# A change to a kernel

A Trainium2 kernel in raw Bass. Each change is traced through the code before it is run; then its result is given, and at the end why.

## The inputs

From the reference program:

~~~python
D_MODEL = 1024
BATCH = 1
SEQ = 512
DEPTH = 1
A_HEADS = 8
A_HEAD_DIM = 64
A_WIDTH = A_HEADS * A_HEAD_DIM
IDX_HEADS = 8
IDX_DIM = 32
TOPK_MAX = 256
DSA_BLOCK = 64
S5_WIDTH = 512
S5_GROUP = 16
S5_GROUPS = S5_WIDTH // S5_GROUP
S5_STATE = 64
DT_MIN = 0.001
DT_MAX = 0.1
GLA_HEADS = 4
GLA_DK = 64
GLA_DV = 128
GLA_QK = GLA_HEADS * GLA_DK
GLA_VW = GLA_HEADS * GLA_DV
GLA_RANK = 16
GLA_TAU = 16.0
GLA_CHUNK = 64
N_BRANCH = 3
BRANCH_WIDTH = 512
D_FF = 2816
CONV_W = 3
EPS = 1e-6
IN_SPLITS = (A_WIDTH, A_WIDTH, A_WIDTH,
             IDX_HEADS * IDX_DIM, IDX_DIM, IDX_HEADS,
             S5_WIDTH,
             GLA_QK, GLA_QK, GLA_VW, GLA_VW,
             GLA_RANK,
             N_BRANCH * D_MODEL)
D_IN = sum(IN_SPLITS)
kernel_name = 'hybrid_gated_dsa_s5_gla_trunk'
~~~

The reference program's inputs, by name, type and shape:

~~~text
x: float32 [1, 512, 1024]
c: float32 [1, 1024]
mix_mod_w: float32 [1, 1024, 3072]
mix_mod_b: float32 [1, 3072]
mix_pre_g: float32 [1, 1024]
mix_post_g: float32 [1, 1024]
w_in: float32 [1, 1024, 6968]
s5_lam_re: float32 [1, 32, 64]
s5_lam_im: float32 [1, 32, 64]
s5_log_dt: float32 [1, 32]
s5_b_re: float32 [1, 32, 64, 16]
s5_b_im: float32 [1, 32, 64, 16]
s5_c_re: float32 [1, 32, 16, 64]
s5_c_im: float32 [1, 32, 16, 64]
s5_d: float32 [1, 512]
s5_w_glu: float32 [1, 512, 1024]
gla_w_gate: float32 [1, 16, 256]
gla_b_gate: float32 [1, 256]
gla_norm_g: float32 [1, 4, 128]
w_branch: float32 [1, 3, 512, 1024]
w_out: float32 [1, 1024, 1024]
ffn_mod_w: float32 [1, 1024, 3072]
ffn_mod_b: float32 [1, 3072]
ffn_pre_g: float32 [1, 1024]
ffn_post_g: float32 [1, 1024]
ffn_w_up: float32 [1, 1024, 5632]
ffn_conv_w: float32 [1, 3, 5632]
ffn_conv_b: float32 [1, 5632]
ffn_w_down: float32 [1, 2816, 1024]
~~~

## The kernel

This version passes the check below. Parts that the changes do not touch are left out, as marked.

~~~python
from contextlib import ExitStack
import math
import concourse.bass as bass
from concourse import mybir
F32 = mybir.dt.float32
F32R = mybir.dt.float32r
U32 = mybir.dt.uint32
ALU = mybir.AluOpType
ACT = mybir.ActivationFunctionType
AX = mybir.AxisListType
P = 128
T = 512
D = 1024
NT = T // P
NK = D // P
HA, DH = 8, 64
HI, DI = 8, 32
TOPK = min(256, T // 4)
BW = 512
NB = BW // P
NBR = 3
SG, SP_, SN = 32, 16, 64
GP = SG // 2
L = P // SP_
NM = T // L
GH, GDK, GDV, GC = 4, 64, 128, 64
NC = T // GC
RANK = 16
TAU = 16.0
FF = 2816
NF = FF // P
EPS = 1e-6
BIG = 1.0e30
TAKEN = -3.4e38
NEVER = -3.3e38
C_AQ, C_AK, C_AV, C_IQ, C_IK, C_IW = 0, 512, 1024, 1536, 1792, 1824
C_U, C_GQ, C_GK, C_GV, C_GR, C_LR, C_GL = 1832, 2344, 2600, 2856, 3368, 3880, 3896
V_MB, V_PRE, V_POST, V_C, V_SD, V_GB, V_GN, V_FMB, V_FPRE, V_FPOST = 0, 24, 32, 40, 48, 52, 54, 58, 82, 90
V_CW, V_CB, V_LR, V_LI, V_N = 98, 230, 274, 290, 306
RING = 3
SW = 256
def count_up(parts):
    at, n = {}, 0
    for name, uses in parts:
        at[name] = n
        n += uses
    return at
SLAB = count_up([("mod", 8), ("iq", 1), ("u", 2), ("q", 2), ("k", 2), ("v", 2), ("gq", 1), ("gk", 1),
                 ("gv", 2), ("gr", 2), ("glu", 2), ("merge", 24), ("out", 4), ("up", 22), ("down", 11), ("end", 0)])
PARTS = ((0, 0), (0, 1), (1, 0))
ACC = count_up([("x", NK), ("iq", 2), ("ik", 1), ("lr", 1), ("iw", 1), ("u", 4), ("q", 4), ("k", 4), ("v", 4),
                ("gq", 2), ("gk", 2), ("gv", 4), ("gr", 4), ("glu", 8), ("merge", 48), ("out", 8), ("up", 44),
                ("down", 4), ("xo", 8)])
SIDE = count_up([("vec", 1), ("mod", 1), ("ctr", 2), ("dots", 24), ("w1", 8), ("lag", 2), ("shift", 8), ("state", 4),
                 ("y", 4), ("z", 2), ("att", 64), ("ya", 4), ("kt", 2), ("kv", 4), ("gatt", 4),
                 ("o", 4), ("ot", 4), ("fmod", 12), ("modg", 1), ("down", 3)])
SLOW = count_up([("rms0", 1), ("pv", 4), ("rms1", 1), ("rms2", 1), ("down", 1), ("rms3", 1)])
def s_use(i):
    return SIDE["att"] + max(2 * i - 1, 0)
def pt_use(i):
    return SIDE["att"] + min(2 * i + 2, 2 * NT * HA - 1)
DOWN_ORDER = (7, 0, 1, 2, 3, 4, 5, 6)
class Steps:
    def __init__(self, eng, sem):
        self.eng, self.sem, self.n = eng, sem, 0
    def do(self, ins):
        ins.then_inc(self.sem, 1)
        self.n += 1
    def settle(self):
        self.eng.wait_ge(self.sem, self.n)
def trunk_kernel(nc, x, c, mix_mod_w, mix_mod_b, mix_pre_g, mix_post_g, w_in, s5_lam_re, s5_lam_im, s5_log_dt,
# ... lines 72 to 75 left out
    with ctx:
        def sb(name, shape, dt=F32):
            return ctx.enter_context(nc.sbuf_tensor(name, shape, dt))
        def sem(name):
            return ctx.enter_context(nc.semaphore(name))
        def sems(name, n):
            return [sem(f"{name}{i}") for i in range(n)]
        with ExitStack() as early:
            def region(stack, name, shape, dt=F32):
                return stack.enter_context(nc.sbuf_tensor(name, shape, dt))
# ... lines 86 to 99 left out
        h_lo = sb("h_lo", [P, NK, T], F32R)
# ... lines 101 to 110 left out
        h_hi = sb("h_hi", [P, NK, T], F32R)
        ys_hi = (ys_hi0, ys_hi1, ys_hi2)
        ff_lo = ys_lo[:, 2].rearrange("p (s a) t -> p s (a t)", s=2)
        a_w1, a_w2, a_u, a_ub, a_q = (arena[:, 0:4096], arena[:, 4096:6144], arena[:, 6144:8192],
                                      arena[:, 8192:10240], arena[:, 10240:12288])
        vT = sb("vT", [P, V_N])
        ident = sb("ident", [P, P])
# ... lines 118 to 138 left out
        bank = [ctx.enter_context(nc.psum_tensor(f"bank{i}", [P, 512], F32)) for i in range(8)]
        x_keep = nc.dram_tensor("x_keep", (P, NK, T), F32).ap()
        u_dram = nc.dram_tensor("u_dram", (SG, SP_, L, NM), F32).ap()
        y_dram = nc.dram_tensor("y_dram", (SG, SP_, L, NM), F32).ap()
        def tiles(region, n):
            return region.rearrange("p (a t) -> p a t", a=n)
# ... lines 145 to 150 left out
        rb = a_wk[:, 1024:1536]
# ... lines 152 to 164 left out
        yback = tiles(a_ph, NB)
# ... lines 166 to 181 left out
        merged, x1 = tiles(a_w1, NK), a_w1t[:, 0:4096].rearrange("p (k t) -> p k t", k=NK)
        msig, mtmp = tiles(a_wk[:, 0:1024], 2), a_wk[:, 1024:1536]
        yT = ys[:, 0:2].rearrange("p b a t -> p (b a) t")
        ff = tiles(arena[:, 0:NF * T], NF)
        cb, gl = tiles(a_k, 4), tiles(a_v[:, 0:1024], 2)
        xo = arena[:, 0:NT * D].rearrange("p (t d) -> p t d", t=NT)
# ... lines 188 to 194 left out
        h2_top, h2_ready = sem("h2_top"), sem("h2_ready")
# ... lines 196 to 200 left out
        acc_out = sems("acc_out", 4)
        side_done = sem("side_done")
        side_out = sems("side_out", 3)
        slow_done = sem("slow_done")
        slow_out = sem("slow_out")
        vstep, astep, gstep = sem("vstep"), sem("astep"), sem("gstep")
        x_in, vec_in, c_in, b_in, dt_in, small_in = (sem(n) for n in (
            "x_in", "vec_in", "c_in", "b_in", "dt_in", "small_in"))
        x_kept, x_back, u_store, ub_in, y_store, y_in, out_st = (sem(n) for n in (
            "x_kept", "x_back", "u_store", "ub_in", "y_store", "y_in", "out_st"))
        consts = sem("consts")
        sq_used = sem("sq_used")
        rms_root, rinv = sem("rms_root"), sem("rinv")
        sq_ready = sem("sq_ready")
        c_sig, c_silu = sem("c_sig"), sem("c_silu")
        mod_ready = sem("mod_ready")
        hx, h_ready = sem("hx"), sem("h_ready")
        dt_exp, s5_ang, s5_trig, s5_pow = sem("dt_exp"), sem("s5_ang"), sem("s5_trig"), sem("s5_pow")
        s5_tables, w2_ready = sem("s5_tables"), sem("w2_ready")
        score_mul = sem("score_mul")
        score_masked = sem("score_masked")
        mask0_ready, mask_ready = sem("mask0_ready"), sem("mask_ready")
        state_ready = sem("state_ready")
        yd_ready, g_ready = sem("yd_ready"), sem("g_ready")
# ... lines 225 to 232 left out
        x1_ready, x2_ready = sem("x1_ready"), sem("x2_ready")
        taps = sem("taps")
        conv_0, conv_1, gelu_out, ff_ready = sem("conv_0"), sem("conv_1"), sem("gelu_out"), sem("ff_ready")
        def acc(n):
            return bank[n % 4]
        def side(n):
            return bank[4 + n % 3]
        slow = bank[7]
        def acc_read(eng, n):
            eng.wait_ge(acc_done, n + 1)
        def acc_copied(eng, n):
            eng.wait_ge(acc_out[n % 4], n // 4 + 1)
        def side_read(eng, n):
            eng.wait_ge(side_done, n + 1)
        def side_copied(eng, n):
            eng.wait_ge(side_out[n % 3], n // 3 + 1)
        def slow_read(eng, n):
            eng.wait_ge(slow_done, n + 1)
        def slow_copied(eng, n):
            eng.wait_ge(slow_out, n + 1)
        def down_bank(m):
            if m < 4:
                return acc(ACC["down"] + m)
            return side(SIDE["down"] + m - 4) if m < 7 else slow
        def slab_k(s, cols=SW):
            return ring[:, s % RING, :].rearrange("p (k n) -> p k n", n=cols)
        def rows(w):
            return w.rearrange("(k p) n -> p k n", p=P)
        def split_no(s):
            return s - SLAB["merge"]
        block = ctx.enter_context(nc.Block())
        def o_part(b):
            return og[:, 2 * (b // 2):2 * (b // 2) + 2, :].rearrange("p t (h d e) -> p t d h e", h=2, d=2)[:, :, b % 2]
        @block.sync
        def _(sp):
            def load(s, view, src):
                if s >= RING:
                    sp.wait_ge(slab_used, s - RING + 1)
                sp.dma_start(view, src).then_inc(slab_in[s % RING], 16)
            def slabs(name, w, col, n):
                for j in range(n):
                    load(SLAB[name] + j, slab_k(SLAB[name] + j), rows(w[:, col + SW * j:col + SW * j + SW]))
            def half_slabs(name, w, col):
                for j in range(2):
                    load(SLAB[name] + j, slab_k(SLAB[name] + j, BW), rows(w[BW * j:BW * j + BW, col:col + BW]))
            win = w_in[0]
            slabs("mod", mix_mod_w[0], 0, 8)
            slabs("iq", win, C_IQ, 1)
            slabs("u", win, C_U, 2)
            slabs("q", win, C_AQ, 2)
            slabs("k", win, C_AK, 2)
            half_slabs("v", win, C_AV)
            slabs("gq", win, C_GQ, 1)
            slabs("gk", win, C_GK, 1)
            half_slabs("gv", win, C_GV)
            slabs("gr", win, C_GR, 2)
            for j in range(2):
                load(SLAB["glu"] + j, slab_k(SLAB["glu"] + j, BW), rows(s5_w_glu[0][:, BW * j:BW * j + BW]))
            for n in range(SIDE["o"], SIDE["o"] + 4):
                side_read(sp, n)
            sp.sem_inc(fmod_used, 1)
            with sp.Fori(1, 3) as it:
                for step in range(6):
                    jj, i = step // NBR, step % NBR
                    for m, (w, kt, col) in enumerate(((win, NK, C_GL + D * i), (w_branch[0, i], NB, 0))):
                        s = SLAB["merge"] + 2 * step + m
                        sp.wait_ge(slab_used, it * 12 + (s - RING + 1 - 12))
                        sp.dma_start(slab_k(s)[:, 0:kt, :], rows(w[:, bass.ds(it * (2 * SW) + (col + SW * (jj - 2)), SW)])
                                     ).then_inc(slab_in[s % RING], 16)
                    sp.wait_ge(fmod_used, it * 6 + (step - 5))
                    sp.dma_start(fmod_slab[:, :, :], rows(ffn_mod_w[0][:, bass.ds(it * (6 * SW) + SW * (step - 6), SW)])
                                 ).then_inc(fmod_in, 16)
            slabs("out", w_out[0], 0, 4)
            up = ffn_w_up[0]
            with sp.Fori(0, 3) as it:
                for m in range(6):
                    s, half, pair = SLAB["up"] + m, m % 2, m // 2
                    at = sp.snap(it * (3 * SW) + (FF * half + SW * pair))
                    free = sp.snap(it * 6 + (s - RING + 1))
                    sp.wait_ge(slab_used, free)
                    sp.dma_start(slab_k(s), rows(up[:, bass.ds(at, SW)])).then_inc(slab_in[s % RING], 16)
            for m in range(18, 22):
                s, col = SLAB["up"] + m, FF * (m % 2) + SW * (m // 2)
                load(s, slab_k(s), rows(up[:, col:col + SW]))
            for j in range(NF // 2):
                s = SLAB["down"] + j
                load(s, slab_k(s, D), rows(ffn_w_down[0][2 * P * j:2 * P * j + 2 * P, :]))
            for tt in range(NT):
                for half in range(2):
                    acc_copied(sp, ACC["xo"] + 2 * tt + half)
                sp.dma_start(out[0, P * tt:P * tt + P, :], xo[:, tt, :]).then_inc(out_st, 16)
            sp.wait_ge(out_st, 16 * NT)
        @block.gpsimd
        def _(pool):
            st = Steps(pool, gstep)
            st.do(pool.memset(ident[:, :], 0.0))
            st.do(pool.memset(wide[:, :], 0.0))
            st.do(pool.memset(chunkmask[:, :], 1.0))
            pool.memset(mean[:, :], 1.0 / D).then_inc(consts, 1)
            st.settle()
            for m, width in ((ident, P), (wide, (L - 1) * SP_ + P)):
# ... lines 334 to 346 left out
            for at, col, n in ((4 * DI, C_IW, HI), (4 * DI + HI, C_LR, RANK), *((DI * r, C_IK, DI) for r in range(4))):
                pool.dma_start(wsmall[:, :, at:at + n], small[:, :, col:col + n]).then_inc(small_in, 16)
            pool.dma_start(wgate[:, :], gla_w_gate[0]).then_inc(small_in, 16)
            for k in range(NK - 4, NK):
# ... lines 351 to 429 left out
        def _(act):
            st = Steps(act, astep)
            def copy(dst, src, signal, scale=1.0):
                act.activation(dst, src, ACT.Copy, scale=scale).then_inc(signal, 1)
            def acc_copy(n, dst, src=None, scale=1.0):
                acc_read(act, n)
                copy(dst, acc(n)[:, :] if src is None else src, acc_out[n % 4], scale)
            def side_copy(n, dst, src=None, scale=1.0):
                side_read(act, n)
                copy(dst, side(n)[:, :] if src is None else src, side_out[n % 3], scale)
            def squares(k, src, norm, signal):
                if k >= 2:
                    act.wait_ge(sq_used, (NK - 1) * norm + k - 1)
                act.activation(sq[:, k % 2], src, ACT.Square).then_inc(signal, 1)
            def root(name):
                slow_copied(act, SLOW[name])
                act.activation(rb, rb, ACT.Sqrt).then_inc(rms_root, 1)
# ... lines 447 to 529 left out
                side_copy(n, toep[:, :, j, :].rearrange("p (g d) q -> p d g q", d=2),
                          side(n)[:, :].rearrange("p (d g q) -> p d g q", d=2, g=GP))
            act.wait_ge(state_ready, 1)
            for b in range(4):
                side_copy(SIDE["y"] + b, yblk.rearrange("p (g d) m -> p d g m", d=2)[:, b % 2, 8 * (b // 2):8 * (b // 2) + 8],
                          side(SIDE["y"] + b)[:, :].rearrange("p (g m) -> p g m", g=8))
            for name, dst, n in (("gq", gq, 2), ("gk", gk, 2), ("gv", gv, 4)):
                for a in range(n):
                    acc_copy(ACC[name] + a, dst[:, a])
            for a in range(GH):
                acc_read(act, ACC["gr"] + a)
                act.activation(sr[:, a], acc(ACC["gr"] + a)[:, :], ACT.Sigmoid).then_inc(r_sig, 1)
            for a in range(2):
                n = SIDE["z"] + a
                side_read(act, n)
                act.activation(e1[:, a], side(n)[:, :], ACT.Abs, bias=vT[:, V_GB + a:V_GB + a + 1]).then_inc(f_abs, 1)
            act.wait_ge(f_abs, 2)
            act.activation(e1, e1, ACT.Exp, scale=-1.0).then_inc(f_exp, 1)
            act.wait_ge(f_exp, 1)
            act.activation(e1, e1, ACT.Ln, bias=1.0).then_inc(f_exp, 1)
            for a in range(NB):
                act.wait_ge(yd_ready, a + 1)
                act.activation(yback[:, a], yback[:, a], ACT.Gelu_apprx_tanh).then_inc(g_ready, 1)
            for a in range(NB):
                n = ACC["glu"] + 2 * a + 1
                acc_read(act, n)
                if a >= 2:
                    acc_copied(act, n - 5)
                act.activation(msig[:, a % 2], acc(n)[:, :], ACT.Sigmoid).then_inc(acc_out[n % 4], 1)
            acc_copied(act, ACC["glu"] + 6)
            act.wait_ge(f_cum, 2)
            act.activation(e1, cum, ACT.Exp, scale=1.0 / TAU).then_inc(g_dec, 1)
# ... lines 562 to 590 left out
            act.activation(stat[:, 16:32], stat[:, 16:32], ACT.Sqrt).then_inc(o_root, 1)
            def top(s, per=0, it=0, kt=NK):
                act.wait_ge(slab_in[s % RING], it * (16 * per // RING) + 16 * (s // RING + 1))
                if split_no(s) >= 2:
                    act.wait_ge(slab_used, it * per + (s - 1))
                act.activation(w_hi[:, split_no(s) % 2, 0:kt * SW], ring[:, s % RING, 0:kt * SW], ACT.Copy
                               ).then_inc(w_top, 1)
            top(SLAB["merge"])
            top(SLAB["merge"] + 1, kt=NB)
            with act.Fori(0, 2) as it:
                for step in range(6):
                    for q in range(2):
                        n = ACC["merge"] + 4 * step + q
                        act.wait_ge(acc_done, it * 24 + (n + 1))
                        act.wait_ge(acc_out[(n - 2) % 4], it * 6 + ((n - 2) // 4 + 1))
                        act.activation(msig[:, q], acc(n)[:, :], ACT.Sigmoid).then_inc(acc_out[n % 4], 1)
                    s = SLAB["merge"] + 2 * step + 2
                    top(s, 12, it)
                    top(s + 1, 12, it, NB)
            act.wait_ge(slab_in[(s + 1) % RING], 16 * ((SLAB["out"] + 1) // RING + 1))
            act.activation(w_hi[:, 1, NB * SW:], ring[:, (s + 1) % RING, NB * SW:], ACT.Copy).then_inc(half_top, 1)
            for k in range(NK):
                n = ACC["out"] + k
                acc_read(act, n)
                st.do(act.activation(yT[:, k], acc(n)[:, :], ACT.Copy))
                if k < 2:
                    acc_copied(act, ACC["merge"] + 46 + k)
                squares(k, acc(n)[:, :], 1, acc_out[n % 4])
                if k % 2 and k < NK - 1:
                    top(SLAB["out"] + 2 + k // 2)
            root("rms1")
            for k in range(NK):
                act.wait_ge(x1_ready, k + 1)
                if k < 2:
                    slow_read(act, SLOW["rms1"])
                squares(k, x1[:, k], 2, sq_ready)
            root("rms2")
            act.wait_ge(fmod_ready, 1)
# ... lines 629 to 634 left out
            act.sem_inc(gelu_out, 2)
            def up_pair(it, pair, s):
                act.wait_ge(taps, it * 3 + (pair + 1))
                slab = SLAB["up"] + 2 * pair + 2
                for r in range(4):
                    n = ACC["up"] + 4 * pair + r
                    act.wait_ge(acc_done, it * 12 + (n + 1))
                    act.wait_ge(gelu_out if r < 2 else ff_ready, it * 6 + (2 * pair + r % 2 + 1))
                    act.activation(cb[:, r], acc(n)[:, :], ACT.Identity, scale=cs[:, s, 2, r:r + 1],
                                   bias=cs[:, s, 3, r:r + 1]).then_inc(conv_0, 1)
                    if r == 1:
                        top(slab, 6, it)
                        for q in range(2):
                            n = ACC["up"] + 4 * pair + q
                            act.wait_ge(acc_out[n % 4], it * 3 + (n // 4 + 1))
                            act.wait_ge(ff_ready, it * 6 + (2 * pair + q + 1))
                            act.activation(gl[:, q], cb[:, q], ACT.Gelu_apprx_tanh).then_inc(gelu_out, 1)
                top(slab + 1, 6, it)
            def ff_top_part(j):
                act.wait_ge(ff_ready, 2 + 2 * j + 2)
                act.activation(ff_hi[:, j % 2], arena[:, 2 * T * j:2 * T * j + 2 * T], ACT.Copy).then_inc(ff_top, 1)
            with act.Fori(0, 3) as it:
                for s in range(3):
# ... lines 658 to 665 left out
            for i, m in enumerate(DOWN_ORDER):
                if m < 4:
                    acc_read(act, ACC["down"] + m)
                    signal = acc_out[(ACC["down"] + m) % 4]
                elif m < 7:
                    side_read(act, SIDE["down"] + m - 4)
                    signal = side_out[(SIDE["down"] + m - 4) % 3]
                else:
                    slow_read(act, SLOW["down"])
                    signal = slow_out
                st.do(act.activation(yT[:, m], down_bank(m)[:, :], ACT.Copy))
                if i < 2:
                    slow_read(act, SLOW["rms2"])
                squares(i, down_bank(m)[:, :], 3, signal)
            root("rms3")
            for n in range(1, 8, 2):
                acc_copy(ACC["xo"] + n, xo[:, n // 2, BW:D])
        @block.vector
        def _(dve):
            st = Steps(dve, vstep)
            tt_, ts, stt = dve.tensor_tensor, dve.tensor_scalar, dve.scalar_tensor_tensor
            def cmul(out_r, out_i, ar, ai, br, bi, t):
                st.do(tt_(t[0], ar, br, ALU.mult))
                st.do(tt_(t[1], ai, bi, ALU.mult))
                st.do(tt_(t[2], ar, bi, ALU.mult))
                st.do(tt_(t[3], ai, br, ALU.mult))
                st.settle()
                st.do(tt_(out_r, t[0], t[1], ALU.subtract))
                st.do(tt_(out_i, t[2], t[3], ALU.add))
            def inverse_rms(norm, n):
                slow_read(dve, n)
                ts(rb, slow[:, :], EPS, None, ALU.add).then_inc(slow_out, 1)
                dve.wait_ge(rms_root, norm + 1)
                dve.reciprocal(rb, rb).then_inc(rinv, 1)
                dve.wait_ge(rinv, norm + 1)
            def modulate(part, slab, count, signal, it=0, per=0):
                for k in range(NK):
                    if k == 0:
                        ts(part, slab[:, 0, :], csil[:, 0:1], None, ALU.mult).then_inc(signal, 1)
                    else:
                        dve.wait_ge(signal, it * per + (count + k))
                        stt(part, slab[:, k, :], csil[:, k:k + 1], part, ALU.mult, ALU.add).then_inc(signal, 1)
            side_copied(dve, SIDE["vec"])
            dve.wait_ge(c_sig, 1)
            tt_(csil[:, :], csil[:, :], vT[:, V_C:V_C + NK], ALU.mult).then_inc(c_silu, 1)
            dve.wait_ge(c_silu, 1)
            for j in range(8):
# ... lines 713 to 718 left out
            for k in range(NK):
                tt_(hT[:, k], xT[:, k], rb, ALU.mult).then_inc(hx, 1)
            side_read(dve, SIDE["mod"])
            stt(mod[:, 0:16], side(SIDE["mod"])[:, 0:16], float(D), vT[:, V_MB:V_MB + 16], ALU.mult, ALU.add
                ).then_inc(side_out[SIDE["mod"] % 3], 1)
            side_copied(dve, SIDE["mod"])
            stt(pre[:, :], mod[:, 8:16], 1.0, vT[:, V_PRE:V_PRE + NK], ALU.add, ALU.mult).then_inc(mod_ready, 1)
            S = [sc[:, i, :] for i in range(28)]
            lr, li = vT[:, V_LR:V_LR + GP], vT[:, V_LI:V_LI + GP]
# ... lines 728 to 733 left out
            ROUND = 1.5 * 2.0 ** 23
# ... lines 735 to 824 left out
            for d in range(HI * (NT - 1)):
# ... lines 826 to 830 left out
                else:
                    dve.wait_ge(score_mul, d)
                    stt(mb[:, tt, 0:w], relu[:, d % 2, 0:w], iw[:, tt, h:h + 1], mb[:, tt, 0:w],
                        ALU.mult, ALU.add).then_inc(score_mul, 1)
            for tt in range(1, NT):
                w = P * (tt + 1)
# ... lines 837 to 846 left out
                st.settle()
                ts(mb[:, tt, 0:w], work[:, 0:w], -1.0, BIG, ALU.add, ALU.mult).then_inc(mask_ready, 1)
            side_read(dve, SIDE["lag"] + 1)
            for hf in range(2):
# ... lines 851 to 866 left out
                z = zst[:, cc].rearrange("p g m -> p (g m)")
                st.do(dve.tensor_tensor_scan(z, rho.rearrange("p g m -> p (g m)"), z, 0.0, ALU.mult, ALU.add))
            st.settle()
            for hf in range(2):
                g = slice(8 * hf, 8 * hf + 8)
                t = [a_tmp[:, 512 * i:512 * i + 512].rearrange("p (g m) -> p g m", g=8) for i in range(4)]
                cmul(xst[:, 0, g, 1:], xst[:, 1, g, 1:], zst[:, 0, g], zst[:, 1, g], ph[:, 0, g], ph[:, 1, g], t)
                st.settle()
            dve.memset(xst[:, :, :, 0:1], 0.0).then_inc(state_ready, 1)
            for a in range(GH):
                n = ACC["gr"] + a
                dve.wait_ge(r_sig, a + 1)
                tt_(sr[:, a], sr[:, a], acc(n)[:, :], ALU.mult).then_inc(acc_out[n % 4], 1)
            for a in range(2):
                n = SIDE["z"] + a
                side_read(dve, n)
                dve.wait_ge(f_abs, a + 1)
                ts(cum[:, a], side(n)[:, :], vT[:, V_GB + a:V_GB + a + 1], 0.0, ALU.add, ALU.min
                   ).then_inc(side_out[n % 3], 1)
# ... lines 886 to 888 left out
            st.do(tt_(cum, cum, e1, ALU.subtract))
            st.settle()
            dve.wait_ge(g_zero, 3)
            for a in range(2):
                dve.tensor_tensor_scan(cum[:, a], keep, cum[:, a], 0.0, ALU.mult, ALU.add).then_inc(f_cum, 1)
            dve.wait_ge(f_cum, 2)
            cc = cum.rearrange("p a t -> p (a t)").rearrange("p (c t) -> p c t", t=GC)
            tt_(tail.rearrange("p a t -> p (a t)").rearrange("p (c t) -> p c t", t=GC),
                cc[:, :, GC - 1:GC].broadcast_to([P, 2 * NC, GC]), cc, ALU.subtract).then_inc(f_tail, 1)
            dve.wait_ge(y_in, 16)
            for a in range(NB):
                stt(yback[:, a], tiles(a_u, NB)[:, a], vT[:, V_SD + a:V_SD + a + 1], yback[:, a],
                    ALU.mult, ALU.add).then_inc(yd_ready, 1)
            for a in range(NB):
                n = ACC["glu"] + 2 * a
                acc_copied(dve, n + 1)
                tt_(ys[:, 1, a].rearrange("p (m j) -> p j m", j=L),
                    acc(n)[:, :].rearrange("p (j m) -> p j m", j=L),
                    msig[:, a % 2].rearrange("p (j m) -> p j m", j=L), ALU.mult).then_inc(acc_out[n % 4], 1)
            dve.wait_ge(g_dec, 3)
            for a in range(2):
                acc_copied(dve, ACC["gq"] + a)
                acc_copied(dve, ACC["gk"] + a)
            stt(gq, gq, GDK ** -0.5, e1, ALU.mult, ALU.mult).then_inc(g_k, 1)
            tt_(e2, gk, e2, ALU.mult).then_inc(g_k, 1)
            tt_(e3, gk, e3, ALU.mult).then_inc(g_k, 1)
            dve.wait_ge(mask0_ready, 1)
            dve.wait_ge(mask_ready, NT - 1)
            for i in range(NT * HA + 2):
# ... lines 918 to 932 left out
                dve.tensor_tensor_reduce(logit[:, i % 2, 0:w], side(n)[:, 0:w], mb[:, tt, 0:w], -(DH ** -0.5), 3.0e38,
                                         ALU.add, ALU.min, amax[:, tt, h:h + 1]).then_inc(side_out[n % 3], 1)
            for pr in range(2):
                side_read(dve, SIDE["kv"] + 2 * pr + 1)
                for ch in range(NC - 1):
# ... lines 938 to 941 left out
                    if ch >= NC - 3:
                        ins.then_inc(side_out[n % 3], 1)
                        side_copied(dve, n)
                    else:
# ... lines 946 to 965 left out
            def rest(s, per=0, it=0, kt=NK):
                dve.wait_ge(w_top, it * per + (split_no(s) + 1))
                tt_(w_lo[:, s % RING, 0:kt * SW], ring[:, s % RING, 0:kt * SW],
                    w_hi[:, split_no(s) % 2, 0:kt * SW].bitcast(F32), ALU.subtract).then_inc(w_ready, 1)
# ... lines 970 to 983 left out
            with dve.Fori(0, 2) as it:
                for step in range(6):
# ... lines 986 to 990 left out
                    for q in range(2):
                        n = ACC["merge"] + 4 * step + q
                        m = merged[:, bass.ds(it * 4 + (2 * jj + q), 1), :].squeeze(1)
                        dve.wait_ge(acc_done, it * 24 + (n + 3))
                        dve.wait_ge(acc_out[n % 4], it * 6 + (n // 4 + 1))
                        dst = m if i == 0 else mtmp
                        tt_(dst, acc(n + 2)[:, :], msig[:, q], ALU.mult).then_inc(acc_out[(n + 2) % 4], 1)
                        dve.wait_ge(acc_out[(n + 2) % 4], it * 6 + ((n + 2) // 4 + 1))
                        if i:
                            tt_(m, m, mtmp, ALU.add).then_inc(merge_sum, 1)
                            dve.wait_ge(merge_sum, it * 8 + (4 * jj + 2 * (i - 1) + q + 1))
                        if i == 2:
# ... lines 1003 to 1010 left out
                    stt(fmod[:, bass.ds(it * 12 + 2 * step, 2)], side(n)[:, 0:2], float(D),
                        vT[:, bass.ds(it * 12 + (V_FMB + 2 * step), 2)], ALU.mult, ALU.add).then_inc(side_out[n % 3], 1)
            dve.wait_ge(half_top, 1)
            s = SLAB["out"] + 1
# ... lines 1015 to 1022 left out
                    dve.wait_ge(fmod_used, 12 + j)
                modulate(gemv[:, j % 2], fmod_slab, NK * (12 + j), gemv_k)
                if j == 1:
                    rest(SLAB["out"] + 3)
            for step in range(9, 12):
                side_copied(dve, SIDE["fmod"] + step)
            st.do(tt_(fpost[:, :], fmod[:, 16:24], vT[:, V_FPOST:V_FPOST + NK], ALU.mult))
            stt(fpre[:, :], fmod[:, 8:16], 1.0, vT[:, V_FPRE:V_FPRE + NK], ALU.add, ALU.mult).then_inc(fmod_ready, 1)
            def residual(factor, signal):
                for k in range(NK):
                    st.do(tt_(yT[:, k], yT[:, k], rb, ALU.mult))
                for k in range(NK):
                    dve.wait_ge(vstep, st.n - NK + k + 1)
                    stt(x1[:, k], yT[:, k], factor[:, k:k + 1], x1[:, k], ALU.mult, ALU.add).then_inc(signal, 1)
            side_read(dve, SIDE["modg"])
            st.do(stt(mod[:, 16:24], side(SIDE["modg"])[:, 0:8], float(D), vT[:, V_MB + 16:V_MB + 24], ALU.mult, ALU.add))
            st.settle()
            tt_(post[:, :], mod[:, 16:24], vT[:, V_POST:V_POST + NK], ALU.mult).then_inc(side_out[SIDE["modg"] % 3], 1)
            side_copied(dve, SIDE["modg"])
            inverse_rms(1, SLOW["rms1"])
            dve.wait_ge(x_back, 16)
            residual(post, x1_ready)
            rest(SLAB["up"])
            dve.wait_ge(x1_ready, NK)
            inverse_rms(2, SLOW["rms2"])
            for k in range(NK):
                tt_(hT[:, k], x1[:, k], rb, ALU.mult).then_inc(hx, 1)
            for k in range(NK):
                dve.wait_ge(h2_top, 2 * k + 2)
                tt_(h_lo[:, k], hT[:, k], h_hi[:, k].bitcast(F32), ALU.subtract).then_inc(h2_ready, 1)
            rest(SLAB["up"] + 1)
            dve.sem_inc(ff_ready, 2)
            def up_pair(it, pair, s):
                for r in range(4):
                    n, j = ACC["up"] + 4 * pair + r, 4 * pair + r
                    dve.wait_ge(conv_0, it * 12 + (j + 1))
                    stt(cb[:, r, 1:], acc(n)[:, 0:T - 1], cs[:, s, 1, r:r + 1], cb[:, r, 1:], ALU.mult, ALU.add
                        ).then_inc(conv_1, 1)
                    dve.wait_ge(conv_1, it * 12 + (j + 1))
                    stt(cb[:, r, 2:], acc(n)[:, 0:T - 2], cs[:, s, 0, r:r + 1], cb[:, r, 2:], ALU.mult, ALU.add
                        ).then_inc(acc_out[n % 4], 1)
                    if r == 1:
                        rest(SLAB["up"] + 2 * pair + 2, 6, it)
                for q in range(2):
                    n = ACC["up"] + 4 * pair + 2 + q
                    dve.wait_ge(acc_out[n % 4], it * 3 + (n // 4 + 1))
                    dve.wait_ge(gelu_out, it * 6 + (2 * pair + q + 3))
                    dst = ff[:, bass.ds(it * 6 + (2 * pair + q), 1), :].squeeze(1) if pair < 9 else ff[:, 2 * pair + q]
                    tt_(dst, gl[:, q], cb[:, 2 + q], ALU.mult).then_inc(ff_ready, 1)
                rest(SLAB["up"] + 2 * pair + 3, 6, it)
            def ff_rest(j):
                dve.wait_ge(ff_top, j + 1)
                tt_(ff_lo[:, j % 2], arena[:, 2 * T * j:2 * T * j + 2 * T], ff_hi[:, j % 2].bitcast(F32), ALU.subtract
                    ).then_inc(ff_split, 1)
            with dve.Fori(0, 3) as it:
                for s in range(3):
                    up_pair(it, s, s)
            up_pair(0, 9, 0)
            for j in range(2):
                ff_rest(j)
            up_pair(0, 10, 1)
            for j in range(2, NF // 2):
                rest(SLAB["down"] + j)
                ff_rest(j)
            inverse_rms(3, SLOW["rms3"])
            residual(fpost, x2_ready)
            for n in range(0, 8, 2):
                acc_read(dve, ACC["xo"] + n)
                dve.tensor_copy(xo[:, n // 2, 0:BW], acc(ACC["xo"] + n)[:, :]).then_inc(acc_out[(ACC["xo"] + n) % 4], 1)
        @block.tensor
        def _(pe):
            def mm(dst, w, moving, start, stop, signal=None, **kw):
                ins = pe.matmul(dst, w, moving, start=start, stop=stop, **kw)
                if signal is not None:
                    ins.then_inc(signal, 1)
            def take(s):
                pe.wait_ge(slab_in[s % RING], 16 * (s // RING + 1))
            def acc_free(n):
                if n >= 4:
                    acc_copied(pe, n - 4)
            def side_free(n):
                if n >= 3:
                    side_copied(pe, n - 3)
            def channel_tile(n, s, q, moving, kt=NK, cols=SW):
                acc_free(n)
                for k in range(kt):
                    mm(acc(n)[:, :], slab_k(s, cols)[:, k, P * q:P * q + P], moving[:, k], k == 0, k == kt - 1,
                       slab_used if k == 0 and q == 0 and s != SLAB["iq"] else acc_done if k == kt - 1 else None)
            def split_tile(n, s, q, moving, kt=NK, used=True, dst=None):
                for k in range(kt):
                    for i, (wp, mp) in enumerate(PARTS):
                        w = (w_hi[:, split_no(s) % 2], w_lo[:, s % RING])[wp].rearrange("p (k n) -> p k n", n=SW)
                        first, last = k == i == 0, k == kt - 1 and i == 2
                        mm(acc(n)[:, :], w[:, k, P * q:P * q + P], moving[mp][:, k], first, last,
                           acc_done if last else slab_used if first and q == 0 else None)
            def project(name, a):
                s = SLAB[name] + a // 2
                if a % 2 == 0:
                    take(s)
                channel_tile(ACC[name] + a, s, a % 2, hT)
            def token_tiles(name):
                for half in range(2):
                    s = SLAB[name] + half
                    take(s)
                    for tt in range(NT):
                        n = ACC[name] + tt
                        if half == 0:
                            acc_free(n)
                        for k in range(4):
                            mm(acc(n)[:, :], hT[:, 4 * half + k, P * tt:P * tt + P], slab_k(s, BW)[:, k, :],
                               half == k == 0, half == 1 and k == 3,
                               slab_used if tt == k == 0 else acc_done if half == 1 and k == 3 else None)
            def modulate(use, j, part, signal, last):
                for q in range(2):
                    mm(side(use)[:, 2 * j + q:2 * j + q + 1], part[:, P * q:P * q + P], mean[:, 0:1], True, True,
                       side_done if last and q else signal if last or q else None)
            def sum_squares(k, name):
                mm(slow[:, :], mean[:, :], sq[:, k % 2], k == 0, k == NK - 1,
                   slow_done if k == NK - 1 else sq_used)
            def dots(d):
                n, tt, h = SIDE["dots"] + d, 1 + d // HI, d % HI
                part, w = slice(DI * (h % 4), DI * (h % 4) + DI), P * (tt + 1)
                side_free(n)
                mm(side(n)[:, 0:w], iqT[part, h // 4, P * tt:P * tt + P], ikT[part, 0:w], True, True, side_done)
# ... lines 1147 to 1151 left out
            pe.transpose(side(n)[:, V_CW + P:V_N], vrow[0:V_N - V_CW - P, 2, :],
                         ident[0:V_N - V_CW - P, 0:V_N - V_CW - P]).then_inc(side_done, 1)
            side_free(SIDE["mod"])
            pe.wait_ge(x_in, 16)
# ... lines 1156 to 1341 left out
            for h in range(GH):
                n = SIDE["ot"] + h
                side_free(n)
                for tt in range(NT):
                    ins = pe.transpose(side(n)[:, P * tt:P * tt + P], og[:, tt, GDV * h:GDV * h + GDV], ident[:, :])
                ins.then_inc(side_done, 1)
            for n in range(SIDE["ya"], SIDE["ya"] + NT):
                side_copied(pe, n)
# ... lines 1350 to 1354 left out
            with pe.Fori(0, 2) as it:
                for step in range(6):
                    i, s = step % NBR, SLAB["merge"] + 2 * step
                    for m, moving, kt in ((0, (h_hi, h_lo), NK), (1, (ys_hi[i], ys_lo[:, i]), NB)):
                        pe.wait_ge(w_ready, it * 12 + (split_no(s) + m + 1))
                        for q in range(2):
                            n = ACC["merge"] + 4 * step + 2 * m + q
                            pe.wait_ge(acc_out[n % 4], it * 6 + n // 4)
                            split_tile(n, s + m, q, moving, kt)
                    n = SIDE["fmod"] + step
# ... lines 1365 to 1369 left out
            pe.wait_ge(m_split, 2 * NK)
            for k in range(NK + 1):
                if k < NK:
                    s = SLAB["out"] + k // 2
                    if k % 2 == 0:
                        pe.wait_ge(w_ready, split_no(s) + 1)
                    if k == 2:
                        pe.wait_ge(half_ready, 1)
                    acc_free(ACC["out"] + k)
                    split_tile(ACC["out"] + k, s, k % 2, (m_hi, m_lo))
                if k:
                    acc_copied(pe, ACC["out"] + k - 1)
                    sum_squares(k - 1, "rms1")
                if k in (3, 5, 7, 8):
                    j = (3, 5, 7, 8).index(k)
                    if j == 0:
                        side_free(SIDE["modg"])
                    pe.wait_ge(gemv_k, NK * (12 + j + 1))
                    modulate(SIDE["modg"], j, gemv[:, j % 2], fmod_used, j == 3)
            for k in range(NK):
                pe.wait_ge(sq_ready, k + 1)
                if k == 0:
                    slow_copied(pe, SLOW["rms1"])
                sum_squares(k, "rms2")
            pe.wait_ge(h2_ready, NK)
            def up_pair(it, pair):
                for r in range(4):
                    n, s = ACC["up"] + 4 * pair + r, SLAB["up"] + 2 * pair + r // 2
                    if r % 2 == 0:
                        pe.wait_ge(w_ready, it * 6 + (split_no(s) + 1))
                    pe.wait_ge(acc_out[n % 4], it * 3 + n // 4)
                    split_tile(n, s, r % 2, (h_hi, h_lo))
            with pe.Fori(0, 3) as it:
                for pair in range(3):
                    up_pair(it, pair)
            for pair in range(9, 11):
                up_pair(0, pair)
            for m in range(4):
                acc_free(ACC["down"] + m)
            for m in range(3):
                side_free(SIDE["down"] + m)
# ... lines 1411 to 1423 left out
                            mm(down_bank(m)[:, :], w[:, col], f[:, tok], j == kk == i == 0, last,
                               done if last else slab_used if kk == m == i == 0 else None)
            for i, m in enumerate(DOWN_ORDER):
                if m < 4:
                    acc_copied(pe, ACC["down"] + m)
                elif m < 7:
                    side_copied(pe, SIDE["down"] + m - 4)
                else:
                    slow_copied(pe, SLOW["down"])
                sum_squares(i, "rms3")
            pe.wait_ge(x2_ready, NK)
            for n in range(8):
                acc_free(ACC["xo"] + n)
                for i in range(4):
                    k = 4 * (n % 2) + i
                    ins = pe.transpose(acc(ACC["xo"] + n)[:, P * i:P * i + P], x1[:, k, P * (n // 2):P * (n // 2) + P],
                                       ident[:, :])
                ins.then_inc(acc_done, 1)
_INS = ['x', 'c', 'mix_mod_w', 'mix_mod_b', 'mix_pre_g', 'mix_post_g', 'w_in', 's5_lam_re', 's5_lam_im', 's5_log_dt', 's5_b_re', 's5_b_im', 's5_c_re', 's5_c_im', 's5_d', 's5_w_glu', 'gla_w_gate', 'gla_b_gate', 'gla_norm_g', 'w_branch', 'w_out', 'ffn_mod_w', 'ffn_mod_b', 'ffn_pre_g', 'ffn_post_g', 'ffn_w_up', 'ffn_conv_w', 'ffn_conv_b', 'ffn_w_down']
_OUTS = [((1, T, D), 'float32')]
def kernel(**inputs):
    import numpy as _np
    import concourse.bacc as _bacc
    from concourse import mybir as _mybir
    from concourse.bass_utils import run_bass_kernel_spmd as _run
    nc = _bacc.Bacc("TRN2", target_bir_lowering=False, num_devices=1)
    arrays, args = {}, []
    for name in _INS:
        a = _np.ascontiguousarray(inputs[name])
        arrays[f"in_{name}_dram"] = a
        args.append(nc.dram_tensor(f"in_{name}_dram", a.shape, _mybir.dt.from_np(a.dtype), kind="ExternalInput").ap())
    for i, (shape, dtype) in enumerate(_OUTS):
        dt = _mybir.dt.from_np(_np.dtype(dtype))
        args.append(nc.dram_tensor(f"out_{i}_dram", shape, dt, kind="ExternalOutput").ap())
# ... lines 1458 to 1461 left out
~~~

## The check

Each version is built for the chip and then run in the instruction-level simulator with its race detector on. The run must end, and the outputs must be finite and agree with the reference within bounds. A version can fail by a data race, a semaphore race, a deadlock, NaN or inf, wrong values, a read of memory that it has not written, or a refusal by the build. The simulator fills memory that was never written with NaN and refuses most reads of bytes that still belong to an earlier tile.

## Change 1, to the kernel above

~~~diff
--- before.py
+++ after.py
@@ -211,6 +211,7 @@
         consts = sem("consts")
         sq_used = sem("sq_used")
         rms_root, rinv = sem("rms_root"), sem("rinv")
+        y_copied = sem("y_copied")
         sq_ready = sem("sq_ready")
         c_sig, c_silu = sem("c_sig"), sem("c_silu")
         mod_ready = sem("mod_ready")
@@ -317,11 +318,11 @@
             for j in range(NF // 2):
                 s = SLAB["down"] + j
                 load(s, slab_k(s, D), rows(ffn_w_down[0][2 * P * j:2 * P * j + 2 * P, :]))
-            for tt in range(NT):
-                for half in range(2):
-                    acc_copied(sp, ACC["xo"] + 2 * tt + half)
-                sp.dma_start(out[0, P * tt:P * tt + P, :], xo[:, tt, :]).then_inc(out_st, 16)
-            sp.wait_ge(out_st, 16 * NT)
+            for n in range(8):
+                acc_copied(sp, ACC["xo"] + n)
+                tok, col = slice(P * (n % NT), P * (n % NT) + P), slice(BW * (n // NT), BW * (n // NT) + BW)
+                sp.dma_start(out[0, tok, col], xo[:, n % NT, col]).then_inc(out_st, 16)
+            sp.wait_ge(out_st, 16 * 8)
         @block.gpsimd
         def _(pool):
             st = Steps(pool, gstep)
@@ -536,6 +537,9 @@
             for name, dst, n in (("gq", gq, 2), ("gk", gk, 2), ("gv", gv, 4)):
                 for a in range(n):
                     acc_copy(ACC[name] + a, dst[:, a])
+            for a in range(NB):
+                act.wait_ge(yd_ready, a + 1)
+                act.activation(yback[:, a], yback[:, a], ACT.Gelu_apprx_tanh).then_inc(g_ready, 1)
             for a in range(GH):
                 acc_read(act, ACC["gr"] + a)
                 act.activation(sr[:, a], acc(ACC["gr"] + a)[:, :], ACT.Sigmoid).then_inc(r_sig, 1)
@@ -547,9 +551,6 @@
             act.activation(e1, e1, ACT.Exp, scale=-1.0).then_inc(f_exp, 1)
             act.wait_ge(f_exp, 1)
             act.activation(e1, e1, ACT.Ln, bias=1.0).then_inc(f_exp, 1)
-            for a in range(NB):
-                act.wait_ge(yd_ready, a + 1)
-                act.activation(yback[:, a], yback[:, a], ACT.Gelu_apprx_tanh).then_inc(g_ready, 1)
             for a in range(NB):
                 n = ACC["glu"] + 2 * a + 1
                 acc_read(act, n)
@@ -612,10 +613,10 @@
             for k in range(NK):
                 n = ACC["out"] + k
                 acc_read(act, n)
-                st.do(act.activation(yT[:, k], acc(n)[:, :], ACT.Copy))
                 if k < 2:
                     acc_copied(act, ACC["merge"] + 46 + k)
                 squares(k, acc(n)[:, :], 1, acc_out[n % 4])
+                copy(yT[:, k], acc(n)[:, :], y_copied)
                 if k % 2 and k < NK - 1:
                     top(SLAB["out"] + 2 + k // 2)
             root("rms1")
@@ -673,13 +674,12 @@
                 else:
                     slow_read(act, SLOW["down"])
                     signal = slow_out
-                st.do(act.activation(yT[:, m], down_bank(m)[:, :], ACT.Copy))
                 if i < 2:
                     slow_read(act, SLOW["rms2"])
                 squares(i, down_bank(m)[:, :], 3, signal)
             root("rms3")
-            for n in range(1, 8, 2):
-                acc_copy(ACC["xo"] + n, xo[:, n // 2, BW:D])
+            for n in (0, 1, 2, 3, 5, 7):
+                acc_copy(ACC["xo"] + n, xo[:, n % NT, BW * (n // NT):BW * (n // NT) + BW])
         @block.vector
         def _(dve):
             st = Steps(dve, vstep)
@@ -873,6 +873,10 @@
                 cmul(xst[:, 0, g, 1:], xst[:, 1, g, 1:], zst[:, 0, g], zst[:, 1, g], ph[:, 0, g], ph[:, 1, g], t)
                 st.settle()
             dve.memset(xst[:, :, :, 0:1], 0.0).then_inc(state_ready, 1)
+            dve.wait_ge(y_in, 16)
+            for a in range(NB):
+                stt(yback[:, a], tiles(a_u, NB)[:, a], vT[:, V_SD + a:V_SD + a + 1], yback[:, a],
+                    ALU.mult, ALU.add).then_inc(yd_ready, 1)
             for a in range(GH):
                 n = ACC["gr"] + a
                 dve.wait_ge(r_sig, a + 1)
@@ -895,10 +899,6 @@
             cc = cum.rearrange("p a t -> p (a t)").rearrange("p (c t) -> p c t", t=GC)
             tt_(tail.rearrange("p a t -> p (a t)").rearrange("p (c t) -> p c t", t=GC),
                 cc[:, :, GC - 1:GC].broadcast_to([P, 2 * NC, GC]), cc, ALU.subtract).then_inc(f_tail, 1)
-            dve.wait_ge(y_in, 16)
-            for a in range(NB):
-                stt(yback[:, a], tiles(a_u, NB)[:, a], vT[:, V_SD + a:V_SD + a + 1], yback[:, a],
-                    ALU.mult, ALU.add).then_inc(yd_ready, 1)
             for a in range(NB):
                 n = ACC["glu"] + 2 * a
                 acc_copied(dve, n + 1)
@@ -1029,11 +1029,14 @@
             st.do(tt_(fpost[:, :], fmod[:, 16:24], vT[:, V_FPOST:V_FPOST + NK], ALU.mult))
             stt(fpre[:, :], fmod[:, 8:16], 1.0, vT[:, V_FPRE:V_FPRE + NK], ALU.add, ALU.mult).then_inc(fmod_ready, 1)
             def residual(factor, signal):
-                for k in range(NK):
-                    st.do(tt_(yT[:, k], yT[:, k], rb, ALU.mult))
-                for k in range(NK):
-                    dve.wait_ge(vstep, st.n - NK + k + 1)
-                    stt(x1[:, k], yT[:, k], factor[:, k:k + 1], x1[:, k], ALU.mult, ALU.add).then_inc(signal, 1)
+                base = st.n
+                for k in range(NK + 2):
+                    if k < NK:
+                        st.do(tt_(yT[:, k], yT[:, k], rb, ALU.mult))
+                    if k >= 2:
+                        dve.wait_ge(vstep, base + k - 1)
+                        stt(x1[:, k - 2], yT[:, k - 2], factor[:, k - 2:k - 1], x1[:, k - 2], ALU.mult, ALU.add
+                            ).then_inc(signal, 1)
             side_read(dve, SIDE["modg"])
             st.do(stt(mod[:, 16:24], side(SIDE["modg"])[:, 0:8], float(D), vT[:, V_MB + 16:V_MB + 24], ALU.mult, ALU.add))
             st.settle()
@@ -1041,6 +1044,7 @@
             side_copied(dve, SIDE["modg"])
             inverse_rms(1, SLOW["rms1"])
             dve.wait_ge(x_back, 16)
+            dve.wait_ge(y_copied, NK)
             residual(post, x1_ready)
             rest(SLAB["up"])
             dve.wait_ge(x1_ready, NK)
@@ -1084,11 +1088,20 @@
             for j in range(2, NF // 2):
                 rest(SLAB["down"] + j)
                 ff_rest(j)
+            for m in DOWN_ORDER:
+                if m < 4:
+                    acc_read(dve, ACC["down"] + m)
+                elif m < 7:
+                    side_read(dve, SIDE["down"] + m - 4)
+                else:
+                    slow_read(dve, SLOW["down"])
+                dve.tensor_copy(yT[:, m], down_bank(m)[:, :]).then_inc(y_copied, 1)
+            dve.wait_ge(y_copied, 2 * NK)
             inverse_rms(3, SLOW["rms3"])
             residual(fpost, x2_ready)
-            for n in range(0, 8, 2):
+            for n in (4, 6):
                 acc_read(dve, ACC["xo"] + n)
-                dve.tensor_copy(xo[:, n // 2, 0:BW], acc(ACC["xo"] + n)[:, :]).then_inc(acc_out[(ACC["xo"] + n) % 4], 1)
+                dve.tensor_copy(xo[:, n - 4, BW:D], acc(ACC["xo"] + n)[:, :]).then_inc(acc_out[(ACC["xo"] + n) % 4], 1)
         @block.tensor
         def _(pe):
             def mm(dst, w, moving, start, stop, signal=None, **kw):
@@ -1108,8 +1121,10 @@
                 for k in range(kt):
                     mm(acc(n)[:, :], slab_k(s, cols)[:, k, P * q:P * q + P], moving[:, k], k == 0, k == kt - 1,
                        slab_used if k == 0 and q == 0 and s != SLAB["iq"] else acc_done if k == kt - 1 else None)
-            def split_tile(n, s, q, moving, kt=NK, used=True, dst=None):
+            def split_tile(n, s, q, moving, kt=NK, ready=None):
                 for k in range(kt):
+                    if ready is not None:
+                        pe.wait_ge(ready, k + 1)
                     for i, (wp, mp) in enumerate(PARTS):
                         w = (w_hi[:, split_no(s) % 2], w_lo[:, s % RING])[wp].rearrange("p (k n) -> p k n", n=SW)
                         first, last = k == i == 0, k == kt - 1 and i == 2
@@ -1376,6 +1391,8 @@
                     if k == 2:
                         pe.wait_ge(half_ready, 1)
                     acc_free(ACC["out"] + k)
+                    if k >= 4:
+                        pe.wait_ge(y_copied, k - 3)
                     split_tile(ACC["out"] + k, s, k % 2, (m_hi, m_lo))
                 if k:
                     acc_copied(pe, ACC["out"] + k - 1)
@@ -1391,14 +1408,13 @@
                 if k == 0:
                     slow_copied(pe, SLOW["rms1"])
                 sum_squares(k, "rms2")
-            pe.wait_ge(h2_ready, NK)
             def up_pair(it, pair):
                 for r in range(4):
                     n, s = ACC["up"] + 4 * pair + r, SLAB["up"] + 2 * pair + r // 2
                     if r % 2 == 0:
                         pe.wait_ge(w_ready, it * 6 + (split_no(s) + 1))
                     pe.wait_ge(acc_out[n % 4], it * 3 + n // 4)
-                    split_tile(n, s, r % 2, (h_hi, h_lo))
+                    split_tile(n, s, r % 2, (h_hi, h_lo), ready=h2_ready if pair == r == 0 else None)
             with pe.Fori(0, 3) as it:
                 for pair in range(3):
                     up_pair(it, pair)
@@ -1430,14 +1446,15 @@
                     side_copied(pe, SIDE["down"] + m - 4)
                 else:
                     slow_copied(pe, SLOW["down"])
+                    pe.wait_ge(y_copied, NK + 1)
                 sum_squares(i, "rms3")
-            pe.wait_ge(x2_ready, NK)
             for n in range(8):
+                half, tt = n // NT, n % NT
+                pe.wait_ge(x2_ready, 4 * half + 4)
                 acc_free(ACC["xo"] + n)
                 for i in range(4):
-                    k = 4 * (n % 2) + i
-                    ins = pe.transpose(acc(ACC["xo"] + n)[:, P * i:P * i + P], x1[:, k, P * (n // 2):P * (n // 2) + P],
-                                       ident[:, :])
+                    ins = pe.transpose(acc(ACC["xo"] + n)[:, P * i:P * i + P],
+                                       x1[:, 4 * half + i, P * tt:P * tt + P], ident[:, :])
                 ins.then_inc(acc_done, 1)
 _INS = ['x', 'c', 'mix_mod_w', 'mix_mod_b', 'mix_pre_g', 'mix_post_g', 'w_in', 's5_lam_re', 's5_lam_im', 's5_log_dt', 's5_b_re', 's5_b_im', 's5_c_re', 's5_c_im', 's5_d', 's5_w_glu', 'gla_w_gate', 'gla_b_gate', 'gla_norm_g', 'w_branch', 'w_out', 'ffn_mod_w', 'ffn_mod_b', 'ffn_pre_g', 'ffn_post_g', 'ffn_w_up', 'ffn_conv_w', 'ffn_conv_b', 'ffn_w_down']
 _OUTS = [((1, T, D), 'float32')]
~~~

### Trace

1. The diff, in order.
- New semaphore `y_copied`.
- sync: the output goes out as eight DMAs, each [128 tokens, 512 columns], and `out_st` is awaited at 128.
- ACT: the `yback` Gelu loop moves ahead of the `gr` sigmoids.
- ACT, out phase: the square comes before the copy to `yT`; the copy signals `y_copied`, not `astep`.
- ACT, down phase: the `yT` copy is removed; ACT copies xo tiles 0, 1, 2, 3, 5, 7.
- DVE: the `y_in` wait and four `yd_ready` instructions move ahead of the `gr` products.
- DVE: `residual` becomes a two-deep pipeline, with a `y_copied` wait before the first call.
- DVE: eight new `tensor_copy` reads of the down banks into `yT`; xo tiles 4 and 6 only.
- PE: `split_tile` takes `ready`; out tiles wait on `y_copied`; `h2_ready` is awaited per k; the slow bank waits for NK+1; the xo transposes become half-major.

2. `yback` order. Can ACT's earlier wait on `yd_ready` deadlock with DVE? DVE now runs `memset(...state_ready)`, then `wait_ge(y_in, 16)`, four `stt`, then the `r_sig` waits. ACT runs Gelu after `yd_ready`, then the `gr` sigmoids that raise `r_sig`. No printed cycle joins the two. ACT's `SIDE["y"]` copies and the gq, gk, gv copies still precede. The issue of the y store and load is left out (partly left out: kernel); nothing printed makes it depend on `gr`. In the printed order this closes.

3. Out phase. The square now signals `acc_out`, so PE could pass `acc_free` while ACT still copies the same bank. `ACC["out"]` is 97, so tile k=4 reuses tile 0's bank. PE then runs `pe.wait_ge(y_copied, k - 3)`: k=4 needs 1, k=5 needs 2, k=7 needs 4. ACT alone raises the semaphore here, in k order, so the value names the right copy. Tiles 4 to 7 are overwritten by up tiles 105 to 108; PE's first such matmul waits `h2_ready >= 1`. That follows DVE's `dve.wait_ge(y_copied, NK)`, x1, hT and h_lo. Closed. ACT's two reads of one bank share an engine.

4. `residual`. With base = st.n, at k=2 the wait is base+1, which is product 0; at k=5 it is base+4, product 3; at k=9 it is base+8, product 7. Each `stt` reads `yT[:, k-2]` after its own product. The Trainium skill warns that DVE order alone does not make a same-engine read after write safe, and the semaphore supplies it here. `fpost` was settled earlier by `st.settle()` in the `modg` lines. Closed.

5. `h2_ready`. The r=0, pair=0 tile waits k+1 for k = 0..7; DVE raises it after each `h_lo[:, k]`, itself after `h2_top` 2k+2. Later tiles follow the eighth wait on PE. On later Fori trips the semaphore already stands at 8. Closed.

6. `y_copied` as a shared counter. ACT raises it to 8, and DVE waits for 8 before its own later increments. Does PE's `NK + 1` wait meet the right one? Only DVE's first copy makes 9, and `DOWN_ORDER[0]` is 7, the slow bank. PE then starts the rms3 sum in `slow` after both readers. DVE waits for 16 before scaling `yT`. The overwrite of old `yT` by these copies follows `dve.wait_ge(x1_ready, NK)`. No semaphore race.

7. Tail. `ACC["xo"]` is 153. Tiles 0 to 3 need `x2_ready >= 4` and transpose x1 slices 0..3; tiles 4 to 7 need 8. Tile 4 reuses tile 0's bank after `acc_free`, so ACT's and DVE's increments of one `acc_out` are separated by PE. The destinations agree: n=4 writes `xo[:, 0, 512:1024]`, n=6 writes `xo[:, 2, 512:1024]`. The eight DMAs cover all of out. xo cannot overlap x1, because x1 has to outlive `ff`, which covers arena 0:11264. Closed.

8. The new reads in the down phase. ACT runs, for m=7, `slow_read(act, SLOW["down"])`, then `squares(i, down_bank(m)[:, :], 3, signal)`. DVE runs `slow_read(dve, SLOW["down"])`, then `dve.tensor_copy(yT[:, m], down_bank(m)[:, :])`. Does any line order those two reads of bank 7? ACT signals `slow_out`; DVE does not wait on it before the copy. DVE signals `y_copied`; ACT does not wait on it. ACT's remaining waits there are `slow_read` of rms2 and, from i=2, `sq_used`, which PE raises. So both engines are released by the same `slow_done` increment.

9. Next trips. m=0 uses `acc(149)`, bank 1: both engines wait `acc_done >= 150`, and again there is no edge. m=4 uses a side bank under `side_done`, the same. On the last trip, m=6, ACT may lag through `sq_used`, and PE's `sum_squares(0)` needs `y_copied >= 9`. That orders later squares behind DVE's first copy, but not ACT's i=0 or i=1 squares behind DVE's reads of those banks.

10. Is a read against a read harmless? The data do not change, so an ordinary overlap test would accept it. But the Trainium skill's PSUM page states that two engines in one bank and quadrant at once collide, ScalarE read with VectorE read included, and that the hardware does not arbitrate: the readers mostly get wrong data. Both instructions read [128, 512], the whole bank in all four quadrants. The old code had ACT do both the copy and the square, so the pair could not overlap; in the `z` step DVE also waits `f_abs` before reading ACT's bank.

11. Could timing keep them apart? DVE's last work before the loop is `ff_rest(10)`, whose `ff_split` signal precedes the down matmuls that use it. DVE is therefore parked at `slow_done` when the final matmul of m=7 completes. ACT has finished `ff_top_part` and is parked as well. Both start together.

12. Weighing. Slots, counts, indices and buffer reuse close. What remains is the unordered ACT and DVE pair on the down banks, met first on bank 7. The forecast is a PSUM bank conflict counted as a data race; the doubt is whether the detector counts two reads, since without that nothing else printed fails.

Verdict before the run: it fails with a data race (chance of passing: 40 in 100).

### Result

The version failed with a data race.

~~~text
PsumBankConflict: PSUM bank conflict (core 0): Activation READ(bank7) and the earlier DVE READ(bank7) both use PSUM bank 7, partitions 0-31, and nothing orders them: the earlier instruction is DVE instruction #971 and engine Activation is only synchronized with DVE instructions through #970.
Prior Instruction I-3562 : DVE TensorCopy wait:S[slow_done]>=8 out=[dt.float32@ys_set+3584:[[6144, 128], [1, 512]]] in=[dt.float32@bank7_set:[[512, 128], [1, 512]]]  update:S[y_copied]++1
Current Instruction I-1600 : ACT Activation wait:S[slow_done]>=7 out=[dt.float32@a_wk_set:[[1536, 128], [1, 512]]] in=[dt.float32@bank7_set:[[512, 128], [1, 512]], 0, 1, 0] func=ActivationFunctionType.Square  update:S[slow_out]++1
~~~

## Trying a fix

Step 8 found this: DVE #971, the TensorCopy released by slow_done>=8, and ACT's Square both read bank 7. ACT's shown slow_done>=7 is the rms2 wait. A repair must order both readers on all eight down banks; DVE can wait for the square's own signal.

~~~diff
--- before.py
+++ after.py
@@ -1091,9 +1091,9 @@
             for m in DOWN_ORDER:
                 if m < 4:
-                    acc_read(dve, ACC["down"] + m)
+                    acc_copied(dve, ACC["down"] + m)
                 elif m < 7:
-                    side_read(dve, SIDE["down"] + m - 4)
+                    side_copied(dve, SIDE["down"] + m - 4)
                 else:
-                    slow_read(dve, SLOW["down"])
+                    slow_copied(dve, SLOW["down"])
                 dve.tensor_copy(yT[:, m], down_bank(m)[:, :]).then_inc(y_copied, 1)
             dve.wait_ge(y_copied, 2 * NK)
~~~

Each DVE copy now follows ACT's square of the same bank, and through it the final matmul. PE overwrites bank 7 only after y_copied reaches 9, and the acc banks only after x2_ready, so early release by the square is harmless. No cycle appears: ACT needs sq_used, PE needs the previous squares and DVE's first copy. All counts stay. The remaining risk is the not yet reached tail, whose printed waits and slices agree. Chance of passing: 90 in 100.

The patched version passed the check.

The run confirms that the waits on ACT's signals remove the bank conflict and that the tail passes the check; the patched version was not run on a chip. The patch cures the fault: the two readers of each down bank are now ordered. It gives up the overlap of a bank's copy with its own square, while DVE may still copy one bank as ACT squares another. The printed code shows no other place to mend.

## Why change 1 failed

The deciding rule is on the Trainium skill's PSUM page: ScalarE and VectorE may not be in one bank and quadrant together, two reads included. Before the change ACT made both reads of every down bank, so its own queue kept them apart. A chip would be harmed whenever the reads overlap: the page measures `PSUM_COLLISION` and mostly wrong data for ScalarE read against VectorE read.

The trace in hindsight. The verdict was right. Step 8 decided it, with the very bank and pair of the message; step 10 supplied the rule that reads collide.

Step 2 rested on left-out lines for the y store and load; the patched version keeps that order and passes, so the doubt closes for the check. Step 11 leaned on a guess: PE's wait on `ff_split` and ACT's `ff_top_part` calls are not printed, so "Both start together" stays unproved; the fault needs only the missing edge.

The result settles step 12's doubt: the detector does count two reads.

To carry over. When a change moves one of two PSUM reads to another engine, check that a wait, or a chain of waits through other engines, orders the two readers wherever they use the same bank and quadrant; a shared wait on the producer does not order them, and ScalarE and VectorE reads of one bank and quadrant collide when they overlap in time.
